# Transformer blocks with sparse, differential and grouped-query attention in split-F32R products

A Trainium2 kernel in raw Bass, and a series of changes to it. Each change is traced through the code, then its result is given.

The kernel runs one transformer block with sparse attention and a gated MLP, then a differential and a grouped-query attention layer whose normalisation is modulated. The kernel's PE multiplies operands split into `hi` and `lo` parts in F32R, accumulating three products per term in the eight PSUM banks; ACT and DVE evacuate and normalise, Pool splits the weights that SP loads through `w_raw`, and SP issues most of the DMAs. Engines are ordered by counted semaphores: `mark` increments an engine's counter, `wait` waits for such a mark, and `Last` remembers who used a bank or buffer last. SBUF buffers live in `ExitStack` scopes whose bytes are handed to later buffers, and `meet` lets a set of engines wait for each other's last marks at those borders. The program is built twice, because marks carried round a loop need the per-trip counts that the first build records in `counts`.

## The inputs

The reference program's inputs, by name, type and shape:

~~~text
x: float32 [1, 512, 1024]
p: float32 [1, 1, 512, 256]
attn_pre_g: float32 [1, 1024]
w_in: float32 [1, 1024, 2072]
cmp_pe_k: float32 [1, 32, 64]
cmp_w1_k: float32 [1, 2048, 128]
cmp_w2_k: float32 [1, 128, 64]
cmp_pe_v: float32 [1, 32, 64]
cmp_w1_v: float32 [1, 2048, 128]
cmp_w2_v: float32 [1, 128, 64]
sinks: float32 [1, 8]
w_o: float32 [1, 1024, 1024]
attn_post_g: float32 [1, 1024]
mlp_pre_g: float32 [1, 1024]
w_gate_up: float32 [1, 1024, 5632]
conv_w: float32 [1, 3, 2816]
conv_b: float32 [1, 2816]
w_down: float32 [1, 2816, 1024]
mlp_post_g: float32 [1, 1024]
w_ple: float32 [1, 256, 1024]
w_ple_gate: float32 [1, 1024, 1024]
c_2: float32 [1, 1024]
ctx_2: float32 [1, 256, 1024]
c_ctx_2: float32 [1024]
ada_w_2: float32 [2, 1024, 3072]
ada_b_2: float32 [2, 3072]
pre_g_2: float32 [2, 1024]
post_g_2: float32 [2, 1024]
w_out_2: float32 [2, 1024, 1024]
a_w_in_2: float32 [1, 1024, 4096]
a_lambda_2: float32 [1, 4, 64]
a_subln_g_2: float32 [1, 128]
b_w_in_2: float32 [1, 1024, 2560]
b_qk_g_2: float32 [1, 2, 128]
~~~

## The kernel

This version passes the check below. Parts that the changes do not touch are left out, as marked.

~~~python
import math
from contextlib import ExitStack, contextmanager
import numpy as np
import concourse.bass as bass
from concourse import mybir
F32 = mybir.dt.float32
F32R = mybir.dt.float32r
ALU = mybir.AluOpType
ACT = mybir.ActivationFunctionType
AX = mybir.AxisListType
P = 128
S = 512
C = 256
D = 1024
KD = D // P
TX, TC = S // P, C // P
TA = TX + TC
HD = 64
GD = 128
GROUPS, PER_G = 2, 4
NCMP, CMP_W = 31, 32
CMP_L, CMP_ST = 32, 16
PE_IN = 256
FF = 2816
KF = FF // P
FT = 256
EPS = 1e-6
BIG = 1e30
HEAD = 1000
LAM_INIT = 0.8 - 0.6 * math.exp(-0.3 * 0)
GELU_C = math.sqrt(2.0 / math.pi)
GELU_A = math.sqrt(0.044715)
NSA_BIAS_W = S + TX * CMP_W
SWA_BIAS_W = 2 * P
class Mark:
    def __init__(self, sem, const, coeff=0, loop=None):
        self.sem, self.const, self.coeff, self.loop = sem, const, coeff, loop
    def value(self):
        if self.loop is None or self.coeff == 0:
            return self.const
        if self.loop.active:
            return self.loop.i * self.coeff + self.const
        return self.const + self.coeff * (self.loop.n - 1)
class Counter:
    def __init__(self, prog, name, start=0):
        self.h = prog.ctx.enter_context(prog.nc.semaphore(name))
        self.name, self.const, self.coeff, self.loop = name, start, 0, None
        prog.counters.append(self)
    def inc(self, instr, by=1):
        instr.then_inc(self.h, by)
        self.const += by
        return Mark(self, self.const, self.coeff, self.loop)
class Engine:
    def __init__(self, prog, e, name, compute=True):
        self.e, self.seen = e, {}
        self.settled = prog.ctx.enter_context(prog.nc.semaphore(name + "_settled"))
        self.done = Counter(prog, name + "_done", HEAD) if compute else None
        if compute:
            e.sem_inc(self.done.h, HEAD)
        prog.engines.append(self)
    def wait(self, *marks):
        for m in marks:
            if m is None:
                continue
            if isinstance(m, (list, tuple)):
                self.wait(*m)
                continue
            fixed = m.loop is None or m.coeff == 0 or not m.loop.active
            key = (m.sem.name, fixed)
            const = m.value() if fixed else m.const
            if self.seen.get(key, -1) >= const:
                continue
            self.seen[key] = const
            self.e.wait_ge(m.sem.h, m.value())
    def mark(self, instr):
        return self.done.inc(instr)
    def settle(self):
        self.e.sem_inc(self.settled, 1)
    def last(self):
        return Mark(self.done, self.done.const, self.done.coeff, self.done.loop)
class Last:
    def __init__(self, prog, name):
        self.prog, self.name, self.marks, self.fresh = prog, name, [], False
        prog.lasts.append(self)
    def set(self, *marks):
        self.marks, self.fresh = [m for m in marks if m is not None], True
    def get(self):
        loop = self.prog.loop_now
        if loop is None or self.fresh:
            return list(self.marks)
        before = []
        for cname, off in self.prog.counts.get((loop.name, self.name), []):
            c = self.prog.by_name(cname)
            before.append(Mark(c, loop.base[cname] + off - c.coeff, c.coeff, loop))
        return list(self.marks) + before
class Loop:
    def __init__(self, name, n):
        self.name, self.n, self.active, self.i, self.base = name, n, True, None, {}
class Prog:
    def __init__(self, nc, ctx, counts):
        self.nc, self.ctx, self.counts = nc, ctx, counts
        self.counters, self.engines, self.lasts, self.loop_now = [], [], [], None
        self.pe = Engine(self, nc.tensor, "pe")
        self.act = Engine(self, nc.scalar, "act")
        self.dve = Engine(self, nc.vector, "dve")
        self.pool = Engine(self, nc.gpsimd, "pool")
        self.sp = Engine(self, nc.sync, "sp", compute=False)
    def by_name(self, name):
        return [c for c in self.counters if c.name == name][0]
    def meet(self, *engines):
        for a in engines:
            a.wait(*[b.last() for b in engines if b.done is not None])
    @contextmanager
    def loop(self, name, n):
# ... lines 115 to 117 left out
        with self.nc.Fori(0, n) as i:
# ... lines 119 to 123 left out
            for x in self.lasts:
                x.fresh = False
            self.loop_now = loop
            yield i
        for c in self.counters:
            self.counts[(name, c.name)] = c.const - start[c.name]
            c.const = start[c.name] + n * (c.const - start[c.name])
            c.coeff, c.loop = 0, None
        for x in self.lasts:
            if x.fresh:
                self.counts[(name, x.name)] = [(m.sem.name, m.const - start[m.sem.name]) for m in x.marks if m.loop is loop]
        for e in self.engines:
            e.seen = {}
        loop.active = False
        self.loop_now = None
class Weights:
    def __init__(self, prog):
        self.p = prog
        c, nc = prog.ctx, prog.nc
        self.raw = c.enter_context(nc.sbuf_tensor("w_raw", [P, 2, 2, 512], F32))
        self.hi = c.enter_context(nc.sbuf_tensor("w_hi", [P, 2, KD, 512], F32R))
        self.lo = c.enter_context(nc.sbuf_tensor("w_lo", [P, 2, KD, 512], F32R))
        self.loaded = [Counter(prog, f"w_loaded{s}") for s in range(2)]
        self.raw_read = [Last(prog, f"w_raw_read{s}") for s in range(2)]
        self.tile_read = [Last(prog, f"w_tile_read{s}") for s in range(2)]
        self.turn = 0
    def push(self, sources, row0=0, chunks=KD):
        p, slot = self.p, self.turn
        self.turn = 1 - self.turn
        width = max(c0 + n for c0, n, _ in sources)
        ready = []
        for q in range(0, chunks, 2):
            r = (q // 2) % 2
            p.sp.wait(self.raw_read[r].get())
            for c0, n, src in sources:
                rows = src[row0 + q * P:row0 + (q + 2) * P, :].rearrange("(c p) n -> p c n", p=P)
                loaded = self.loaded[r].inc(p.sp.e.dma_start(self.raw[:, r, :, c0:c0 + n], rows), 16)
            raw = self.raw[:, r, :, 0:width]
            hi, lo = self.hi[:, slot, q:q + 2, 0:width], self.lo[:, slot, q:q + 2, 0:width]
            p.pool.wait(loaded, self.tile_read[slot].get())
            p.pool.settle()
            a = p.pool.mark(p.pool.e.tensor_scalar(hi, raw, 1.0, 0.0, ALU.mult, ALU.add))
            p.pool.wait(a)
            b = p.pool.mark(p.pool.e.tensor_tensor(lo, raw, hi, ALU.subtract))
            self.raw_read[r].set(b)
            ready.append(b)
        return Tile(self, slot, ready)
class Tile:
    def __init__(self, w, slot, ready):
        self.w, self.slot, self.ready = w, slot, ready
    def hl(self, k, c0, n):
        return self.w.hi[:, self.slot, k, c0:c0 + n], self.w.lo[:, self.slot, k, c0:c0 + n]
    def release(self, mark):
        self.w.tile_read[self.slot].set(mark)
def three(e, out, a, b, start, stop):
    e.matmul(out, a[0], b[0], start=start, stop=False)
    e.matmul(out, a[0], b[1], start=False, stop=False)
    return e.matmul(out, a[1], b[0], start=False, stop=stop)
def split(prog, hi, lo, ps, ready, free, scale=None, gain=None, shift=None, tmp=None, tmp_free=None, twin=None):
    act, dve = prog.act, prog.dve
    act.wait(ready, free)
    if shift is not None:
        a = act.mark(act.e.activation(hi, ps, ACT.Identity, bias=shift, scale=gain))
    else:
        k = gain if gain is not None else (1.0 if scale is None else scale)
        a = act.mark(act.e.activation(hi, ps, ACT.Copy, scale=k))
    if twin is not None:
        a = act.mark(act.e.copy(twin, ps))
    dve.wait(ready, free, a)
    if shift is not None:
        dve.wait(tmp_free)
        t = dve.mark(dve.e.tensor_scalar(tmp, ps, gain, shift, ALU.mult, ALU.add))
        dve.wait(t, a)
        b = dve.mark(dve.e.tensor_tensor(lo, tmp, hi, ALU.subtract))
    elif gain is not None or scale is not None:
        dve.wait(a)
        b = dve.mark(dve.e.scalar_tensor_tensor(lo, ps, gain if gain is not None else scale, hi, ALU.mult, ALU.subtract))
    else:
        dve.wait(a)
        b = dve.mark(dve.e.tensor_tensor(lo, ps, hi, ALU.subtract))
    return a, b
class Kernel:
    def __init__(self, nc, ins, outs, counts):
        self.nc, self.ins, self.outs = nc, ins, outs
        self.ctx = ExitStack()
        with self.ctx:
            self.p = Prog(nc, self.ctx, counts)
            self.build()
    def sb(self, ctx, name, shape, dt=F32, side="left"):
        return ctx.enter_context(self.nc.sbuf_tensor(name, shape, dt, side=side))
    def load(self, out, src, sem=None):
        self.n_loads += 1
        c = sem or Counter(self.p, f"load{self.n_loads}")
        return c.inc(self.p.sp.e.dma_start(out, src), 16)
    def store(self, out, src, after):
        self.n_loads += 1
        c = Counter(self.p, f"store{self.n_loads}")
        self.p.sp.wait(after)
        m = c.inc(self.p.sp.e.dma_start(out, src), 16)
        self.stores.append(m)
        return m
    def row(self, v):
        return v.rearrange("(a n) -> a n", a=1).partition_broadcast(P)
    def rsqrt(self, out, ssq, n, count, ready):
        p = self.p
        p.dve.wait(ready)
        a = p.dve.mark(p.dve.e.tensor_scalar(ssq, ssq, 1.0 / count, EPS, ALU.mult, ALU.add))
        p.pool.wait(a, self.const_ready)
        return p.pool.mark(p.pool.e.tensor_tensor(out, ssq, self.minus_half[:, 0:n], ALU.pow))
    def to_columns(self, rows, nt, chunks, hi, lo, ready, gains=None, shifts=None, tmp=None):
        p, w = self.p, nt * P
        banks = 2 if w > 512 else 1
        half = w // banks
        parts = gains or [(0, nt, None, None)]
        marks = []
        for k in range(chunks):
            b0 = 2 * (k % 4)
            ps = self.ps[:, b0:b0 + banks, 0:half]
            p.pe.wait(ready, self.bank[b0].get(), self.const_ready)
            for t in range(nt):
                c = t * P
                m = p.pe.e.transpose(self.ps[:, b0 + c // half, c % half:c % half + P],
                                     rows[:, t, k * P:(k + 1) * P], self.ident[:, :])
            m = p.pe.mark(m)
            ends = []
            for t0, n, gain, shift in parts:
                for c0 in range(t0 * P, (t0 + n) * P, half):
                    c1 = min((t0 + n) * P, (c0 // half + 1) * half)
                    self.split_part(c0, c1, b0, half, k, hi, lo, m, gain, shift, tmp, ends)
            self.bank[b0].set(*ends[-1])
            marks.append(ends[-1])
        return marks[-1]
    def split_part(self, c0, c1, b0, half, k, hi, lo, m, gain, shift, tmp, ends):
        src = self.ps[:, b0 + c0 // half, c0 % half:c0 % half + c1 - c0]
        i = len(ends) % 2
# ... lines 259 to 273 left out
    def out_rows(self, jobs_ready, y, nt, nh, banks):
        p = self.p
        for t in range(nt):
            p.act.wait(jobs_ready[t])
            m = p.act.mark(p.act.e.copy(y[:, t, nh * 512:(nh + 1) * 512], self.ps[:, banks[t], :]))
            self.bank[banks[t]].set(m)
        return m
    def add_normed(self, x, y, gains, junk, ready):
        p, nt, stat = self.p, len(x), self.stat
        for t in range(nt):
            p.act.wait(ready, p.act.last())
            m = p.act.mark(p.act.e.activation(junk, y[:, t, :], ACT.Square, accum_out=stat[:, 0, t:t + 1]))
        r = self.rsqrt(stat[:, 1, 0:nt], stat[:, 0, 0:nt], nt, D, m)
        out = []
        for t in range(nt):
            p.dve.wait(r)
            a = p.dve.mark(p.dve.e.scalar_tensor_tensor(y[:, t, :], y[:, t, :], stat[:, 1, t:t + 1], gains[t],
                                                        ALU.mult, ALU.mult))
            p.dve.wait(a)
            out.append(p.dve.mark(p.dve.e.tensor_tensor(x[t], x[t], y[:, t, :], ALU.add)))
        return out
# ... lines 295 to 311 left out
    def attention(self, units, st, pbuf, pthi, ptlo, depth, filler=None):
# ... lines 313 to 315 left out
        def sbank(n, c):
            return (n % 2) if depth == 2 else c
        def banks_of(u):
            return (1, u["w"]) if u["w"] <= 512 else (2, u["w"] // 2)
        def scores(n):
# ... lines 321 to 324 left out
                b = self.S0 + sbank(n, c)
                pe.wait(self.bank[b].get())
                for i, (q, k) in enumerate(u["qk"]):
                    m = pe.e.matmul(self.ps[:, b, 0:half], q, k(u["k0"] + c * half, u["k0"] + (c + 1) * half),
                                    start=i == 0, stop=i == len(u["qk"]) - 1)
            m = pe.mark(m)
            b = self.S0 + sbank(n, 0)
            sc = self.ps[:, b:b + nb, 0:half] if nb > 1 else self.ps[:, b, 0:half]
            s = st[:, n % 4, :]
            dve.wait(m)
            if u["bias"] is not None:
                dve.wait(u.get("bias_ready"))
                dve.settle()
                a = dve.mark(dve.e.tensor_tensor_reduce(sc, sc, u["bias"], 1.0, u.get("init", 3e38), ALU.add, ALU.min,
                                                        s[:, 0:1]))
            else:
                a = dve.mark(dve.e.tensor_reduce(s[:, 0:1], sc, AX.XY if nb > 1 else AX.X, ALU.min))
            pr = pbuf[:, n % depth, 0:u["w"]]
            act.wait(a)
            e = act.mark(act.e.activation(pr.rearrange("p (a b) -> p a b", a=nb) if nb > 1 else pr, sc, ACT.Exp,
                                          bias=s[:, 0:1], scale=-1.0, accum_out=s[:, 1:2]))
            if u.get("sink") is not None:
                e2 = act.mark(act.e.activation(s[:, 2:3], s[:, 0:1], ACT.Exp, bias=u["sink"]))
                state[n, "exp"] = e2
            else:
# ... lines 350 to 355 left out
        def turn(n):
# ... lines 357 to 368 left out
            src = self.ps[0:kw, b0:b0 + nb, 0:per * P] if nb > 1 else self.ps[0:kw, b0, 0:per * P]
            hi, lo = (x[0:kw, n % depth, 0:nk * P] for x in (pthi, ptlo))
            if nb > 1:
                hi, lo = (x.rearrange("p (a b) -> p a b", a=nb) for x in (hi, lo))
            a, b = split(p, hi, lo, src, m, state.get((n - depth, "values")))
            for c in range(nb):
                self.bank[b0 + c].set(a, b)
# ... lines 376 to 410 left out
    def build(self):
        nc, p, ins, ctx = self.nc, self.p, self.ins, self.ctx
        self.n_loads, self.stores = 0, []
        self.ps = ctx.enter_context(nc.psum_tensor("ps", [P, 8, 512], F32))
# ... lines 415 to 433 left out
        self.x_dram = nc.dram_tensor("x_scratch", [P, TX, D], F32).ap()
        self.gate_dram = nc.dram_tensor("gate_scratch", [3, D], F32).ap()
# ... lines 436 to 456 left out
    def xin(self):
        return self.ins["x"].rearrange("(t p) d -> p t d", p=P)
# ... lines 459 to 591 left out
                def post(o, s):
                    a = dve.mark(dve.e.reciprocal(s[:, 3:4], s[:, 1:2]))
                    dve.wait(a, gates_ready)
                    b = dve.mark(dve.e.tensor_tensor(s[:, 4:5], s[:, 3:4],
                                                     gates[:, t, bass.ds(g * 12 + (head * 3 + which), 1)], ALU.mult))
                    dve.wait(b)
                    if which == 0:
                        return dve.mark(dve.e.tensor_scalar(part[:, 0, :], o, s[:, 4:5], None, ALU.mult))
                    dst = part[:, 1, :] if which == 1 else orow[:, t, bass.ds(g * 256 + head * HD, HD)]
                    return dve.mark(dve.e.scalar_tensor_tensor(dst, o, s[:, 4:5], part[:, which - 1, :], ALU.mult, ALU.add))
                return post
            def swa_post(head, t):
                def post(o, s):
                    a = dve.mark(dve.e.tensor_tensor(s[:, 3:4], s[:, 1:2], s[:, 2:3], ALU.add))
                    dve.wait(a)
                    a = dve.mark(dve.e.reciprocal(s[:, 4:5], s[:, 3:4]))
                    dve.wait(a)
                    dst = orow[:, t, bass.ds(g * 256 + (512 + head * HD), HD)]
                    return dve.mark(dve.e.tensor_scalar(dst, o, s[:, 4:5], None, ALU.mult))
                return post
            def qk(head, t, hh, lo):
                return [(qst[:, head, t * P:(t + 1) * P], hh), (qst[0:HD, head, t * P:(t + 1) * P], lo)]
# ... lines 614 to 671 left out
    def modulation_end(self, s, m):
        p, layer, ins = self.p, m["layer"], self.ins
        rows = self.sb(s, f"mod_rows{layer}", [1, 3, D])
        lb = self.load(rows[:, 0, :], ins["ada_b_2"][layer:layer + 1, 2 * D:3 * D])
        lg = self.load(rows[:, 1, :], ins["post_g_2"][layer:layer + 1, :])
        p.pe.wait(p.dve.last(), self.const_ready)
        for stream in range(2):
            acc = m["acc"]
            b = 5 + stream
            p.pe.wait(self.bank[b].get())
            for j in range(2 * KD):
                t = p.pe.e.matmul(self.ps[:, b, j:j + 1], acc[:, stream, j * P:(j + 1) * P], self.ones[:, 0:1], start=True, stop=True)
            t = p.pe.mark(t)
            mod = self.mod[:, 2 * layer + stream, :, :]
            p.dve.wait(t)
            a = p.dve.mark(p.dve.e.tensor_tensor(mod, self.ps[:, b, 0:2 * KD].rearrange("p (a k) -> p a k", a=2),
                                                 self.adab[:, layer, :].rearrange("p (a k) -> p a k", a=2), ALU.add))
            self.bank[b].set(a)
            p.dve.wait(a)
            a = p.dve.mark(p.dve.e.scalar_tensor_tensor(mod[:, 1, :], mod[:, 1, :], 1.0, self.gx[:, 2 + layer, :], ALU.add, ALU.mult))
            if (layer, stream) == (1, 1):
                continue
            p.pe.wait(self.bank[7].get())
            for hf in range(2):
                p.pe.wait(self.bank[7].get())
                t = p.pe.mark(p.pe.e.matmul(self.ps[0:1, 7, :], self.ones[:, 0:1],
                                            acc[:, stream, 2 * D + hf * 512:2 * D + (hf + 1) * 512], start=True, stop=True))
                p.dve.wait(t, lb, lg, p.dve.last(), self.gate_stored)
                a = p.dve.mark(p.dve.e.tensor_tensor(rows[:, 2, hf * 512:(hf + 1) * 512], self.ps[0:1, 7, :],
                                                     rows[:, 0, hf * 512:(hf + 1) * 512], ALU.add))
                self.bank[7].set(a)
            p.dve.wait(a)
            a = p.dve.mark(p.dve.e.tensor_tensor(rows[:, 2, :], rows[:, 2, :], rows[:, 1, :], ALU.mult))
            self.gate_stored = self.store(self.gate_dram[2 * layer + stream:2 * layer + stream + 1, :], rows[:, 2, :], a)
        self.p.dve.wait(self.gate_stored)
    def project_out(self, s, h, rows):
# ... lines 708 to 715 left out
        for nh in range(2):
            w = self.w.push([(0, 512, ins["w_o"][:, nh * 512:(nh + 1) * 512])])
            done.append([self.rows_product(h, w, KD, t, 4 * nh + t, 0, 512, ready) for t in range(TX)])
            w.release(done[-1][-1])
        with p.loop("modulation0", KD // 2) as i:
            for e in range(2):
                self.modulation_step(mod, e, i * 2 + e)
# ... lines 723 to 726 left out
        a = self.add_normed([x[:, t, :] for t in range(TX)], rows, [gain[:, :]] * TX, junk[:, :], m)
        self.x_stored = self.store(self.x_dram[:, :, :], x[:, :, :], a[-1])
        m = self.rms_rows(x, rows, TX, self.stat, a)
        ready = self.to_columns(rows, TX, KD, h[0], h[1], m, gains=[(0, TX, self.gx[:, 1, :], None)])
        p.dve.wait(self.x_stored)
        return ready
    def block_one_mlp(self, h, h_ready, s_h):
        self.s_gated = ExitStack()
        s = self.s_gated
        self.gated = self.sb(s, "g_hi", [P, KF, S], F32R), self.sb(s, "g_lo", [P, KF, S], F32R)
        with ExitStack() as s2:
            self.gate_up(s2, h, h_ready, *self.gated)
            self.p.meet(*self.all_engines)
    def block_one_down(self, x):
        p, ins = self.p, self.ins
        pe, act, dve, pool = self.engines4
        with self.s_gated as s:
            y = self.sb(s, "y4", [P, TX, D])
            gain = self.sb(s, "post2", [P, D])
            junk = self.sb(s, "junk4", [P, D])
            p.sp.wait(dve.last(), act.last(), pe.last(), self.x_stored)
            lx = [self.load(x[:, :, :], self.x_dram[:, :, :]), self.load(gain[:, :], self.row(ins["mlp_post_g"]))]
            parts = (8, 6, 4, 4)
            with p.loop("w_down", 2) as nh:
                k0 = 0
                for c in parts:
                    w = self.w.push([(0, 512, ins["w_down"][:, bass.ds(nh * 512, 512)])], row0=k0 * P, chunks=c)
                    done = [self.rows_product(self.gated, w, c, t, t, 0, 512, None, start=k0 == 0, stop=k0 + c == KF, k0=k0)
                            for t in range(TX)]
                    w.release(done[-1])
                    k0 += c
                for t in range(TX):
                    act.wait(done[t])
                    m = act.mark(act.e.copy(y[:, t, bass.ds(nh * 512, 512)], self.ps[:, t, :]))
                    self.bank[t].set(m)
            dve.wait(lx)
            self.x_ready = self.add_normed([x[:, t, :] for t in range(TX)], y, [gain[:, :]] * TX, junk[:, :], act.last())
            p.meet(*self.all_engines)
    def rms_rows_in_place(self, x, nt, stat, ready):
        p = self.p
        act = p.act
        act.wait(ready)
        for t in range(nt):
            for hf in range(2):
                act.wait(self.bank[hf].get())
                m = act.mark(act.e.activation(self.ps[:, hf, :], x[:, t, hf * 512:(hf + 1) * 512], ACT.Square,
                                              accum_out=self.halves[:, hf, t:t + 1]))
                self.bank[hf].set(m)
        p.dve.wait(m)
        a = p.dve.mark(p.dve.e.tensor_tensor(stat[:, 0, 0:nt], self.halves[:, 0, 0:nt], self.halves[:, 1, 0:nt], ALU.add))
        r = self.rsqrt(stat[:, 1, 0:nt], stat[:, 0, 0:nt], nt, D, a)
        act.wait(r, m)
        for t in range(nt):
            m = act.mark(act.e.activation(x[:, t, :], x[:, t, :], ACT.Copy, scale=stat[:, 1, t:t + 1]))
        return m
    def gate_up(self, s, h, h_ready, ghi, glo):
        p, ins = self.p, self.ins
        pe, act, dve, pool = self.engines4
        conv = self.sb(s, "conv_wb", [P, 4, KF])
        lc = [self.load(conv[:, 0:3, :], ins["conv_w"]), self.load(conv[:, 3, :], ins["conv_b"])]
# ... lines 787 to 834 left out
    def block_one_gate(self, x):
        p, ins = self.p, self.ins
        pe, act, dve, pool = self.engines4
        KP = PE_IN // P
        with ExitStack() as s:
            hi, lo = self.sb(s, "x5_hi", [P, KD, S], F32R), self.sb(s, "x5_lo", [P, KD, S], F32R)
            phi, plo = self.sb(s, "p_hi", [P, KP, S], F32R), self.sb(s, "p_lo", [P, KP, S], F32R)
            prow = self.sb(s, "p_rows", [P, TX, PE_IN])
# ... lines 843 to 846 left out
            lp = self.load(prow[:, :, :], ins["p"].rearrange("(t p) d -> p t d", p=P))
            r1 = self.to_columns(x, TX, KD, hi, lo, lx)
            r2 = self.to_columns(prow, TX, KP, phi, plo, lp)
            th_read = [Last(p, f"tanh_read{i}") for i in range(2)]
            with p.loop("ple", 2) as nh:
                w = self.w.push([(0, 512, ins["w_ple_gate"][:, bass.ds(nh * 512, 512)])])
                we = self.w.push([(0, 512, ins["w_ple"][:, bass.ds(nh * 512, 512)])], chunks=KP)
                mg = [self.rows_product((hi, lo), w, KD, t, t, 0, 512, [r1, r2]) for t in range(TX)]
                w.release(mg[-1])
                me = [self.rows_product((phi, plo), we, KP, t, 4 + t, 0, 512, None) for t in range(TX)]
# ... lines 857 to 859 left out
                for t in range(TX):
                    tt = th[:, t % 2, :]
                    act.wait(mg[t], th_read[t % 2].get())
                    a = act.mark(act.e.activation(tt, self.ps[:, t, :], ACT.Tanh, scale=0.5))
                    self.bank[t].set(a)
                    dve.wait(a, me[t])
                    b = dve.mark(dve.e.scalar_tensor_tensor(tt, tt, 1.0, self.ps[:, 4 + t, :], ALU.add, ALU.mult))
                    self.bank[4 + t].set(b)
                    dve.wait(b)
                    xs = x[:, t, bass.ds(nh * 512, 512)]
                    b = dve.mark(dve.e.scalar_tensor_tensor(xs, tt, 0.5, xs, ALU.mult, ALU.add))
                    th_read[t % 2].set(b)
            self.x_stored = self.store(self.x_dram[:, :, :], x[:, :, :], dve.last())
            self.modulation_end(s, mod)
            dve.wait(self.x_stored)
            p.meet(*self.all_engines)
    def differential(self):
        p, ins = self.p, self.ins
        pe, act, dve, pool = self.engines4
        with ExitStack() as s:
            h = (self.sb(s, "h6_hi", [P, KD, TA * P], F32R), self.sb(s, "h6_lo", [P, KD, TA * P], F32R))
            rows = self.sb(s, "rows6", [P, TA, D])
            stat = self.stat
            tmp = self.sb(s, "shift_tmp", [P, 2, 384])
            p.sp.wait(self.x_stored)
            ctx_in = ins["ctx_2"].rearrange("(t p) d -> p t d", p=P)
            lx = [self.load(rows[:, 0:TX, :], self.x_dram[:, :, :]), self.load(rows[:, TX:TA, :], ctx_in)]
            m = self.rms_rows_in_place(rows, TA, stat, lx)
            mod = lambda layer: [(0, TX, self.mod[:, 2 * layer, 1, :], self.mod[:, 2 * layer, 0, :]),
                                 (TX, TC, self.mod[:, 2 * layer + 1, 1, :], self.mod[:, 2 * layer + 1, 0, :])]
            ready = self.to_columns(rows, TA, KD, h[0], h[1], m, gains=mod(0), tmp=tmp)
            p.meet(*self.all_engines)
            with ExitStack() as s2:
                self.differential_heads(s2, h, ready, rows)
                p.meet(*self.all_engines)
            with ExitStack() as s2:
                x, c = self.sb(s2, "x7", [P, TX, D]), self.sb(s2, "c7", [P, TC, D])
                gain = self.sb(s2, "post7", [P, 2, D])
                junk = self.sb(s2, "junk7", [P, D])
                p.sp.wait(dve.last(), act.last(), pe.last())
                lx = [self.load(x[:, :, :], self.x_dram[:, :, :]), self.load(c[:, :, :], ctx_in),
                      self.load(gain[:, 0, :], self.row(self.gate_dram[0, :])),
                      self.load(gain[:, 1, :], self.row(self.gate_dram[1, :]))]
                ready = self.to_columns(rows, TA, KD, h[0], h[1], dve.last())
                for nh in range(2):
                    w = self.w.push([(0, 512, ins["w_out_2"][0][:, nh * 512:(nh + 1) * 512])])
                    banks = [(TA * nh + t) % 8 for t in range(TA)]
                    done = [self.rows_product(h, w, KD, t, banks[t], 0, 512, ready) for t in range(TA)]
                    w.release(done[-1])
                    m = self.out_rows(done, rows, TA, nh, banks)
                gains = [gain[:, 0, :]] * TX + [gain[:, 1, :]] * TC
                xc = [x[:, t, :] for t in range(TX)] + [c[:, t, :] for t in range(TC)]
                dve.wait(lx)
                a = self.add_normed(xc, rows, gains, junk[:, :], m)
                self.x_stored = self.store(self.x_dram[:, :, :], x[:, :, :], a[-1])
                for t in range(TA):
                    act.wait(a[t])
                    m = act.mark(act.e.activation(rows[:, t, :], xc[t], ACT.Square, accum_out=stat[:, 0, t:t + 1]))
                r = self.rsqrt(stat[:, 1, 0:TA], stat[:, 0, 0:TA], TA, D, m)
                act.wait(r, m)
                for t in range(TA):
                    m = act.mark(act.e.activation(rows[:, t, :], xc[t], ACT.Copy, scale=stat[:, 1, t:t + 1]))
                ready = self.to_columns(rows, TA, KD, h[0], h[1], m, gains=mod(1), tmp=tmp)
                dve.wait(self.x_stored)
                p.meet(*self.all_engines)
            self.grouped(s, h, ready, rows, stat)
            p.meet(*self.all_engines)
    def rope(self, out, t2, x, cos, sin, half, ready):
        dve = self.p.dve
        n = x.shape[1]
        shape = [P, n, half]
        dve.wait(ready, dve.last())
        dve.mark(dve.e.tensor_tensor(out, x, cos.rearrange("p (o n) -> p o n", o=1).to_broadcast([P, n, 2 * half]), ALU.mult))
        a = sin.rearrange("p (o n) -> p o n", o=1)
        dve.mark(dve.e.tensor_tensor(t2[:, :, 0:half], x[:, :, half:2 * half], a[:, :, 0:half].to_broadcast(shape), ALU.mult))
        m = dve.mark(dve.e.tensor_tensor(t2[:, :, half:2 * half], x[:, :, 0:half], a[:, :, half:2 * half].to_broadcast(shape), ALU.mult))
        dve.wait(m)
        return dve.mark(dve.e.tensor_tensor(out, out, t2, ALU.add)), m
    def differential_heads(self, s, h, h_ready, orow):
        p, ins = self.p, self.ins
        pe, act, dve, pool = self.engines4
        sb = lambda n, sh, dt=F32: self.sb(s, n, sh, dt)
        w_in = ins["a_w_in_2"][0]
# ... lines 943 to 971 left out
        GB, TB = 5, 7
        def head(hd):
# ... lines 974 to 1005 left out
            w.release(m)
            pool.wait(d, gsub_ready)
            zm = pool.mark(pool.e.tensor_tensor(zg[:, :, :], zg[:, :, :],
                                                gsub[:, :].rearrange("p (o n) -> p o n", o=1).to_broadcast([P, TA, P]), ALU.mult))
            p.meet(pe, act, dve)
            def post(t, sub):
                def f(o, s_):
                    a = dve.mark(dve.e.reciprocal(s_[:, 3:4], s_[:, 1:2]))
                    dve.wait(a, lam_ready)
                    if sub == 0:
                        return dve.mark(dve.e.tensor_scalar(o1[:, :], o, s_[:, 3:4], None, ALU.mult))
                    a = dve.mark(dve.e.tensor_tensor(s_[:, 4:5], s_[:, 3:4], lam[:, 0:1], ALU.mult))
                    dve.wait(a)
                    a = dve.mark(dve.e.scalar_tensor_tensor(ot[:, t, :], o, s_[:, 4:5], o1[:, :], ALU.mult, ALU.add))
                    dve.wait(a)
                    dve.mark(dve.e.tensor_tensor_reduce(oj[:, :], ot[:, t, :], ot[:, t, :], 1.0, 0.0, ALU.mult, ALU.add,
                                                        ss[:, 0, t:t + 1]))
                    return a
                return f
# ... lines 1025 to 1043 left out
    def grouped(self, s, h, h_ready, orow, stat):
# ... lines 1045 to 1048 left out
        with ExitStack() as s2:
# ... lines 1050 to 1069 left out
            self.S0, self.T0, self.O0 = 0, 2, 4
            def normed(done, banks, gain, hi, lo, tb, nt, beside):
                for t in range(nt):
                    act.wait(done[t])
# ... lines 1074 to 1079 left out
                a = dve.mark(dve.e.tensor_scalar(ss[:, 0, 0:2 * nt], ss[:, 0, 0:2 * nt], 1.0 / GD, EPS, ALU.mult, ALU.add))
                pool.wait(a, mh_ready)
                r = pool.mark(pool.e.tensor_tensor(ss[:, 1, 0:2 * nt], ss[:, 0, 0:2 * nt], mh[:, 0:2 * nt], ALU.pow))
                out = []
# ... lines 1084 to 1106 left out
            for t in range(TA):
                self.bank[banks[t]].set(dve.mark(dve.e.tensor_tensor(vlo[:, t, :], self.ps[:, banks[t], 256:512],
                                                                     vhi[:, t, :], ALU.subtract)))
            p.meet(pe, act, dve)
            with p.loop("gqa_groups", 2) as g:
                for pair in range(2):
                    col = g * 512 + pair * 256
# ... lines 1114 to 1119 left out
                    for t in range(TX):
                        z = self.ps[:, banks[t], 256:512]
                        b = dve.mark(dve.e.scalar_tensor_tensor(zg[:, t, :], zg[:, t, :], 1.0, z, ALU.add, ALU.mult))
                        self.bank[banks[t]].set(b)
                    p.meet(pe, act, dve)
                    def post(t, e):
                        def f(o, s_):
                            a = dve.mark(dve.e.tensor_scalar(s_[:, 3:4], s_[:, 1:2], 2.0, None, ALU.mult))
                            dve.wait(a)
                            a = dve.mark(dve.e.reciprocal(s_[:, 4:5], s_[:, 3:4]))
                            dve.wait(a)
                            dst = orow[:, t, bass.ds(col + e * GD, GD)]
                            return dve.mark(dve.e.scalar_tensor_tensor(dst, o, s_[:, 4:5], zg[:, t, e * GD:(e + 1) * GD],
                                                                       ALU.mult, ALU.mult))
                        return f
                    units = []
                    for e in range(2):
                        for t in range(TX):
                            q = [x[:, e, t * P:(t + 1) * P] for x in (qhi, qlo)]
                            kk = [(lambda a, b, x=x: x[:, bass.ds(g, 1), a:b].rearrange("p o n -> p (o n)")) for x in (khi, klo)]
                            units.append(dict(qk=[(q[0], kk[0]), (q[0], kk[1]), (q[1], kk[0])], k0=0, w=T6, bias=None, vw=P,
                                              v=lambda k: (vhi[:, k, bass.ds(g * GD, GD)], vlo[:, k, bass.ds(g * GD, GD)]),
                                              post=post(t, e)))
                    self.attention(units, st, pbuf, pthi, ptlo, 1)
                    p.meet(pe, act, dve)
            p.meet(*self.all_engines)
        with ExitStack() as s2:
            x = self.sb(s2, "x9", [P, TX, D])
            gain = self.sb(s2, "post9", [P, D])
            junk = self.sb(s2, "junk9", [P, D])
            p.sp.wait(dve.last(), act.last(), pe.last())
            lx = [self.load(x[:, :, :], self.x_dram[:, :, :]), self.load(gain[:, :], self.row(self.gate_dram[2, :]))]
            ready = self.to_columns(orow, TX, KD, h[0], h[1], dve.last())
            for nh in range(2):
                w = self.w.push([(0, 512, ins["w_out_2"][1][:, nh * 512:(nh + 1) * 512])])
                banks = [4 * nh + t for t in range(TX)]
                done = [self.rows_product(h, w, KD, t, banks[t], 0, 512, ready) for t in range(TX)]
                w.release(done[-1])
# ... lines 1158 to 1163 left out
def constants():
    c = {"ident": np.eye(P, dtype=np.float32)}
    slopes = np.exp2(-8.0 * (np.arange(16, dtype=np.float32) + 1.0) / 16).astype(np.float32)
    pr = np.arange(P)[:, None]
    alibi = np.zeros((GROUPS, P, PER_G, NSA_BIAS_W + SWA_BIAS_W), np.float32)
    dist = pr + (S - P) - np.arange(S)[None, :]
    n = np.arange(CMP_W)
    dist_c = (np.arange(TX)[None, :, None] * P + np.arange(P)[:, None, None]) - (n * CMP_ST + CMP_L - 1)[None, None, :]
    ok_c = (dist_c >= 0) & (n < NCMP)
    dist_s = P + pr - np.arange(SWA_BIAS_W)[None, :]
    for g in range(GROUPS):
        for e in range(PER_G):
            nsa, swa = slopes[8 + g * PER_G + e], slopes[g * PER_G + e]
            alibi[g, :, e, 0:S] = np.where(dist >= 0, nsa * dist, BIG)
            alibi[g, :, e, S:NSA_BIAS_W] = np.where(ok_c, nsa * dist_c, BIG).reshape(P, TX * CMP_W)
            alibi[g, :, e, NSA_BIAS_W:] = np.where((dist_s >= 0) & (dist_s < P), swa * dist_s, BIG)
    c["alibi"] = alibi
    c["cmp_valid"] = ok_c.astype(np.float32)
    for name, hd in (("a", HD), ("b", GD)):
        axis = hd // 2
        freqs = (10000.0 ** (-np.arange(0, axis, 2, dtype=np.float32) / axis)).astype(np.float32)
        tok = np.arange(S)
        ang = np.concatenate([(tok // 64).astype(np.float32)[:, None] * freqs,
                              (tok % 64).astype(np.float32)[:, None] * freqs], axis=-1).astype(np.float32)
        cos, sin = np.cos(ang), np.sin(ang)
        for nm, v in (("cos", np.concatenate([cos, cos], -1)), ("sin", np.concatenate([-sin, sin], -1))):
            c[f"{nm}_{name}"] = np.ascontiguousarray(v.reshape(TX, P, hd).transpose(1, 0, 2).astype(np.float32))
    return c
def lay_out(a):
    by_feature = lambda v, *lead: np.ascontiguousarray(np.moveaxis(np.reshape(v, (*lead, -1, P)), -1, 0))
    o = {
        "x": a["x"][0], "p": a["p"][0, 0], "w_in": a["w_in"][0],
        "attn_pre_g": by_feature(a["attn_pre_g"][0]), "mlp_pre_g": by_feature(a["mlp_pre_g"][0]),
        "pre_g_2": by_feature(a["pre_g_2"], 2),
        "cmp_w1_k": a["cmp_w1_k"][0], "cmp_w2_k": a["cmp_w2_k"][0],
        "cmp_w1_v": a["cmp_w1_v"][0], "cmp_w2_v": a["cmp_w2_v"][0],
        "cmp_pe_k": by_feature(a["cmp_pe_k"][0]), "cmp_pe_v": by_feature(a["cmp_pe_v"][0]),
        "sinks": a["sinks"][0], "w_o": a["w_o"][0], "attn_post_g": a["attn_post_g"][0],
        "w_gate_up": a["w_gate_up"][0], "conv_w": by_feature(a["conv_w"][0], 3), "conv_b": by_feature(a["conv_b"][0]),
        "w_down": a["w_down"][0], "mlp_post_g": a["mlp_post_g"][0],
        "w_ple": a["w_ple"][0], "w_ple_gate": a["w_ple_gate"][0],
        "c_2": by_feature(a["c_2"][0]), "c_ctx_2": by_feature(a["c_ctx_2"]), "ctx_2": a["ctx_2"][0],
        "ada_w_2": a["ada_w_2"], "ada_b_2": a["ada_b_2"], "ada_b_cols": by_feature(a["ada_b_2"][:, 0:2 * D], 2),
        "post_g_2": a["post_g_2"], "w_out_2": a["w_out_2"], "a_w_in_2": a["a_w_in_2"], "b_w_in_2": a["b_w_in_2"],
        "a_lambda_2": np.reshape(a["a_lambda_2"][0], -1), "a_subln_g_2": a["a_subln_g_2"][0],
        "b_qk_g_2": np.reshape(a["b_qk_g_2"][0], -1),
    }
    o.update(constants())
    return {k: np.ascontiguousarray(v) for k, v in o.items()}
def program(arrays, counts):
    import concourse.bacc as bacc
    nc = bacc.Bacc("TRN2", target_bir_lowering=False, num_devices=1)
    ins = {n: nc.dram_tensor("in_" + n, a.shape, mybir.dt.from_np(a.dtype), kind="ExternalInput").ap()
           for n, a in arrays.items()}
    outs = {"out": nc.dram_tensor("out_0", (S, D), F32, kind="ExternalOutput").ap()}
    Kernel(nc, ins, outs, counts)
    return nc
def kernel(**inputs):
    from concourse.bass_utils import run_bass_kernel_spmd as run
    arrays = lay_out({k: np.asarray(v) for k, v in inputs.items()})
    counts = {}
    program(arrays, counts)
    nc = program(arrays, counts)
    r = run(nc, [{"in_" + n: a for n, a in arrays.items()}], core_ids=[0])
    return np.reshape(r.results[0]["out_0"], (1, S, D))
~~~

## The check

Each version is built for the chip and then run in the instruction-level simulator with its race detector on. The run must end, and the outputs must be finite and agree with the reference within bounds. A version can fail by a data race (a PSUM bank conflict among them), a semaphore race, a deadlock, NaN or inf, wrong values, a read of memory that it has not written, or a refusal by the build. The simulator fills memory that was never written with NaN and refuses most reads of bytes that still belong to an earlier tile.

## Change 1, to the kernel above

~~~diff
--- before.py
+++ after.py
@@ -53,7 +53,6 @@
 class Engine:
     def __init__(self, prog, e, name, compute=True):
         self.e, self.seen = e, {}
-        self.settled = prog.ctx.enter_context(prog.nc.semaphore(name + "_settled"))
         self.done = Counter(prog, name + "_done", HEAD) if compute else None
         if compute:
             e.sem_inc(self.done.h, HEAD)
@@ -74,8 +73,6 @@
             self.e.wait_ge(m.sem.h, m.value())
     def mark(self, instr):
         return self.done.inc(instr)
-    def settle(self):
-        self.e.sem_inc(self.settled, 1)
     def last(self):
         return Mark(self.done, self.done.const, self.done.coeff, self.done.loop)
 class Last:
@@ -161,8 +158,7 @@
             raw = self.raw[:, r, :, 0:width]
             hi, lo = self.hi[:, slot, q:q + 2, 0:width], self.lo[:, slot, q:q + 2, 0:width]
             p.pool.wait(loaded, self.tile_read[slot].get())
-            p.pool.settle()
-            a = p.pool.mark(p.pool.e.tensor_scalar(hi, raw, 1.0, 0.0, ALU.mult, ALU.add))
+            a = p.pool.mark(p.pool.e.tensor_copy(hi, raw))
             p.pool.wait(a)
             b = p.pool.mark(p.pool.e.tensor_tensor(lo, raw, hi, ALU.subtract))
             self.raw_read[r].set(b)
@@ -334,7 +330,6 @@
             dve.wait(m)
             if u["bias"] is not None:
                 dve.wait(u.get("bias_ready"))
-                dve.settle()
                 a = dve.mark(dve.e.tensor_tensor_reduce(sc, sc, u["bias"], 1.0, u.get("init", 3e38), ALU.add, ALU.min,
                                                         s[:, 0:1]))
             else:
~~~

The change deletes the `settled` semaphore, the `settle` method and both its calls, and has Pool write `hi` in `push` with `tensor_copy` instead of `tensor_scalar`. Two things are to be checked: whether `tensor_tensor_reduce` in `scores` is accepted and still starts only after `m` and `bias_ready`, and whether `tensor_copy` leaves in `hi` an F32R value that `lo` completes to `raw`.

In `scores`, DVE runs `dve.wait(m)`, then `dve.wait(u.get("bias_ready"))`, then the reduce. Each wait on a mark either emits `wait_ge` or finds in `seen` that an earlier DVE wait reached that count. `settle` ran only `self.e.sem_inc(self.settled, 1)`. `settled` is a bare semaphore and no `Counter`, while every printed `Mark` is built on a `Counter`, so `dve_done` still advances by one per marked instruction. In `differential_heads` a `tensor_tensor_reduce` already stands directly behind `dve.wait(a)` on a fresh mark. The reduce is therefore accepted, and it still follows both marks.

In `push`, `hi` is a view of `self.hi`, declared F32R, and `raw` is F32. Multiplying by 1.0 and adding 0.0 gives back the same value, so the rounding came from the write into F32R. `tensor_copy(hi, raw)` writes the same view. `p.pool.wait(a)` holds the subtraction until `hi` is stored, so `lo` receives what the rounding took away.

Each trip still makes two Pool marks, so `ready` and `raw_read` keep their counts.

Verdict: it passes the check.

Result: the version passed the check.

## Change 2, on top of change 1

~~~diff
--- before.py
+++ after.py
@@ -756,7 +756,7 @@
                     self.bank[t].set(m)
             dve.wait(lx)
             self.x_ready = self.add_normed([x[:, t, :] for t in range(TX)], y, [gain[:, :]] * TX, junk[:, :], act.last())
-            p.meet(*self.all_engines)
+            p.meet(*self.engines4)
     def rms_rows_in_place(self, x, nt, stat, ready):
         p = self.p
         act = p.act
@@ -867,7 +867,7 @@
             self.x_stored = self.store(self.x_dram[:, :, :], x[:, :, :], dve.last())
             self.modulation_end(s, mod)
             dve.wait(self.x_stored)
-            p.meet(*self.all_engines)
+            p.meet(*self.engines4)
     def differential(self):
         p, ins = self.p, self.ins
         pe, act, dve, pool = self.engines4
~~~

The change ends `block_one_down` and `block_one_gate` with a meeting of `engines4` in place of `all_engines`. Two things are to be checked: whether the loads of `block_one_gate`, `prow` included, start only after all use of the bytes of `y4`, `post2` and `junk4`, and whether the load into `rows6` starts only after every read that `modulation_end` makes of `acc`.

`block_one_down` ends in `add_normed`, which uses `y4`, `post2` and `junk4` on ACT and DVE. `engines4` unpacks to `pe, act, dve, pool`; these four still wait for each other, and SP takes no wait from the meeting. Whether `prow` arrives too early need not be settled, because the second place breaks by itself.

`modulation_end` runs two streams; layer 0 was `modulation0`, so this is layer 1. In stream 0, SP waits in `self.store(self.gate_dram[...], rows[:, 2, :], a)` for a DVE mark that follows the `hf` = 1 matmul. Stream 1 then issues 16 matmuls on `acc[:, stream, j * P:(j + 1) * P]` and leaves at `if (layer, stream) == (1, 1):` without a store, so SP learns nothing of them.

The narrowed meeting gives SP no wait either. `differential` has `p.sp.wait(self.x_stored)`, but that store was issued before `modulation_end`. It completes, and SP loads `rows[:, 0:TX, :]` into `rows6`, on bytes that the closed scope has given up, while PE may still read stream 1 of `acc`. That is a data race.

Verdict: it fails with a data race.

Result: the version failed with a data race.

~~~text
RaceCondition: Single-core race (core 0)
WRITE(rows6) without proper synchronization with prior op READ(mod_acc1) which is PE instruction #4147, but this WRITE is only synchronized with PE instructions through #4146. The current op is SDMA packets on HWDGE queue of SP (qSPDynamicHW) engines 0,1,2,3,4,5,6,7,8,9,10,11,12,13,14,15 (#246 on engine 0).
Prior Instruction I-8244 :  PE Matmult out=[dt.float32@ps_set+3072:[[4096, 128], [1, 1]]] in=[dt.float32@ones_set:[[128, 128], [1, 1]], dt.float32@mod_acc1_set+3072:[[6144, 128], [1, 128]]] start_tensor_calc=True stop_tensor_calc=True tile_size=(128, 128) tile_position=(0, 0) 
[cut]
~~~

## Change 3, to the kernel above

~~~diff
--- before.py
+++ after.py
@@ -161,8 +161,7 @@
             raw = self.raw[:, r, :, 0:width]
             hi, lo = self.hi[:, slot, q:q + 2, 0:width], self.lo[:, slot, q:q + 2, 0:width]
             p.pool.wait(loaded, self.tile_read[slot].get())
-            p.pool.settle()
-            a = p.pool.mark(p.pool.e.tensor_scalar(hi, raw, 1.0, 0.0, ALU.mult, ALU.add))
+            a = p.pool.mark(p.pool.e.tensor_copy(hi, raw))
             p.pool.wait(a)
             b = p.pool.mark(p.pool.e.tensor_tensor(lo, raw, hi, ALU.subtract))
             self.raw_read[r].set(b)
~~~

The change removes `p.pool.settle()` from `push` and has Pool write `hi` with `tensor_copy` instead of a `tensor_scalar` that multiplies by one and adds zero. Two things are to be checked: whether the Pool write of `hi` still starts only after `loaded` and `tile_read`, and whether `tensor_copy` leaves in `hi` an F32R value that `lo` completes to `raw`.

In `push`, SP loads each source into `self.raw[:, r, :, ...]` and adds 16 to `self.loaded[r]`; `loaded` is the mark of the last one. Pool then runs `p.pool.wait(loaded, self.tile_read[slot].get())`, and the write of `hi` is now its next instruction. The removed line only added one to `pool_settled`, a bare semaphore outside `prog.counters`, so neither mark depended on it. The write of `hi` still begins after the data has landed and after PE has released the slot.

`self.hi` is declared F32R and `w_raw` F32, and both views cover two chunks of `width` columns. The old instruction computed the value times 1.0 plus 0.0, which is the value itself, so the F32R rounding belonged to the write. `tensor_copy(hi, raw)` makes the same write into the same view. The subtraction waits on `a` and reads the stored `hi`, so `lo` holds the remainder of `raw`.

`raw_read[r]` is set to `b`, which follows `a`, so SP refills that half only after both Pool reads.

Verdict: it passes the check.

Result: the version passed the check.
